# A change to a kernel

A Trainium2 kernel in raw Bass. Each change is traced through the code before it is run; then its result is given, and at the end why.

## The inputs

From the reference program:

~~~python
D_MODEL = 1024
BATCH = 1
SEQ = 512
DEPTH = 2
DEC_BATCH = 8
DEC_SEQ = 1
PAST_LEN = 1024
PAGE_SIZE = 128
N_MIXERS = 2
N_CONV_LAYERS = (DEPTH + 1) // 2
N_ATTN_LAYERS = DEPTH // 2
SC_WIDTH = 3
GROUPS = ((128, 1), (512, 4), (2048, 16))
N_GROUPS = len(GROUPS)
H_SLOT = 8
HEAD_DIM = 64
ATTN_WIDTH = H_SLOT * HEAD_DIM
QKV_WIDTH = N_GROUPS * 3 * ATTN_WIDTH
N_BUCKETS = 32
MAX_DISTANCE = 2048
QB = 128
D_FF = 2816
FFN_CONV_WIDTH = 3
EPS = 1e-6
SCALE = HEAD_DIM ** -0.5
NEG = -1e30
kernel_name = 'hybrid_shortconv_dilated_swa_convffn_step'
_drawn_inputs = setup_inputs
def setup_inputs(seed: int = 0) -> dict:
    key = jax.random.key(seed)
    ks = jax.random.split(key, 24)
    def nrm(k, shape, scale):
        return scale * jax.random.normal(k, shape, jnp.float32)
    buf = [min(win, PAST_LEN) for win, _ in GROUPS]
    return {
        'x_prompt': nrm(ks[0], (BATCH, SEQ, D_MODEL), 1.0),
        'x_sample': nrm(ks[1], (DEC_BATCH, DEC_SEQ, D_MODEL), 1.0),
        'state_sc_conv': nrm(ks[2], (N_CONV_LAYERS, DEC_BATCH, SC_WIDTH - 1, D_MODEL), 1.0),
        'cache_kv_d1': nrm(ks[3], (N_ATTN_LAYERS, DEC_BATCH, buf[0], 2, H_SLOT, HEAD_DIM), 1.0),
        'cache_kv_d4': nrm(ks[4], (N_ATTN_LAYERS, DEC_BATCH, buf[1], 2, H_SLOT, HEAD_DIM), 1.0),
        'cache_kv_d16': nrm(ks[5], (N_ATTN_LAYERS, DEC_BATCH, buf[2], 2, H_SLOT, HEAD_DIM), 1.0),
        'state_ffn_conv': nrm(ks[6], (DEPTH, DEC_BATCH, FFN_CONV_WIDTH - 1, D_FF), 1.0),
        'norm_mix': 1.0 + nrm(ks[7], (DEPTH, D_MODEL), 0.02),
        'norm_ffn': 1.0 + nrm(ks[8], (DEPTH, D_MODEL), 0.02),
        'sc_w_in': nrm(ks[9], (N_CONV_LAYERS, D_MODEL, 3 * D_MODEL), D_MODEL ** -0.5),
        'sc_conv_w': nrm(ks[10], (N_CONV_LAYERS, SC_WIDTH, D_MODEL), SC_WIDTH ** -0.5),
        'sc_w_out': nrm(ks[11], (N_CONV_LAYERS, D_MODEL, D_MODEL), D_MODEL ** -0.5),
        'attn_w_qkv': nrm(ks[12], (N_ATTN_LAYERS, D_MODEL, QKV_WIDTH), D_MODEL ** -0.5),
        'attn_q_norm': 1.0 + nrm(ks[13], (N_ATTN_LAYERS, HEAD_DIM), 0.02),
        'attn_k_norm': 1.0 + nrm(ks[14], (N_ATTN_LAYERS, HEAD_DIM), 0.02),
        'attn_w_out': nrm(ks[15], (N_ATTN_LAYERS, ATTN_WIDTH, D_MODEL), ATTN_WIDTH ** -0.5),
        'rel_bias': nrm(ks[16], (N_BUCKETS, N_GROUPS * H_SLOT), 0.5),
        'ffn_w_gate': nrm(ks[17], (DEPTH, D_MODEL, D_FF), D_MODEL ** -0.5),
        'ffn_w_up': nrm(ks[18], (DEPTH, D_MODEL, D_FF), D_MODEL ** -0.5),
        'ffn_conv_w': nrm(ks[19], (DEPTH, FFN_CONV_WIDTH, D_FF), FFN_CONV_WIDTH ** -0.5),
        'ffn_conv_b': nrm(ks[20], (DEPTH, D_FF), 0.02),
        'ffn_w_down': nrm(ks[21], (DEPTH, D_FF, D_MODEL), D_FF ** -0.5),
    }
def setup_inputs(seed=0):
    import zlib
    import numpy as np
    out = dict(_drawn_inputs(seed))
    spreads = {}
    factors = {'attn_q_norm': 8.0, 'attn_k_norm': 4.128, 'ffn_conv_b': 5.049}
    for name, (base, spread) in spreads.items():
        noise = np.random.default_rng([zlib.crc32(name.encode()), seed]).standard_normal(out[name].shape)
        drawn = base * np.exp(spread * noise) if base else spread * noise
        out[name] = __import__('jax').numpy.asarray(drawn.astype(out[name].dtype))
    for name, factor in factors.items():
        out[name] = (out[name] * factor).astype(out[name].dtype)
    return out
~~~

## The kernel

This version passes the check below. Parts that the changes do not touch are left out, as marked.

~~~python
import math
from contextlib import ExitStack
import numpy as np
import concourse.bass as bass
from concourse import mybir
F32 = mybir.dt.float32
F32R = mybir.dt.float32r
ALU = mybir.AluOpType
ACT = mybir.ActivationFunctionType
AX_X = mybir.AxisListType.X
P = 128
D = 1024
DK = D // P
SEQ = 512
NS = 8
HALF = 260
HP = SEQ // 2
HS = NS // 2
FF = 2816
FK = FF // P
# ... lines 21 to 23 left out
NP_ = AW // P
# ... lines 25 to 35 left out
BIG = 3.0e38
EPS = 1e-6
SCALE = DH ** -0.5
NCLS = 4
# ... lines 40 to 46 left out
PC_MIX, PC_FFN, PC_SCW = 0, 2 * DK, 4 * DK
PC_L = (7 * DK, 7 * DK + 4 * FK)
NPC = 7 * DK + 8 * FK
# ... lines 50 to 55 left out
def bias_onehot():
    t = np.zeros((NB + 1, VW), np.float32)
    for g, off, n, top in ((0, 0, V0, SEQ - 1), (1, V0, 256, P - 1), (2, V0 + 256, 256, P - 1)):
        step = (1, 1, NCLS)[g]
# ... lines 60 to 74 left out
class Stage:
# ... lines 76 to 80 left out
    def chunk(self, it, c):
        return it * self.per_body + (self.chunk0 + c)
# ... lines 83 to 90 left out
class Chain:
    def __init__(self, eng, sem):
        self.eng, self.sem, self.base = eng, sem, 0
        self.it, self.per, self.local = 0, 0, 0
    def begin(self, it=0, per=0):
        self.it, self.per, self.local = it, per, 0
    def after(self, ins):
        ins.then_inc(self.sem, 1)
        self.local += 1
        self.eng.wait_ge(self.sem, self.it * self.per + (self.base + self.local))
# ... lines 101 to 103 left out
def build(nc, x_prompt, x_sample, state_sc, cache1, cache4, cache16, state_ffn, norm_mix, norm_ffn, sc_w_in,
# ... lines 105 to 113 left out
    with ExitStack() as ctx:
        def sb(name, shape, dt=F32):
            return ctx.enter_context(nc.sbuf_tensor(name, shape, dt))
        def sem(name):
            return ctx.enter_context(nc.semaphore(name))
        x = sb("x", [P, DK, 2, HALF])
        with ExitStack() as same:
            hh = same.enter_context(nc.sbuf_tensor("hh", [P, DK, 2, HALF], F32R))
            hl = same.enter_context(nc.sbuf_tensor("hl", [P, DK, 2, HALF], F32R))
        held = sb("held", [P, 2 * DK * 2 * HALF])
        r = sb("r", [P, 2, HALF])
        ssq = sb("ssq", [P, 2, HALF])
# ... lines 126 to 130 left out
        sv = sb("sv", [P, CO])
        sq = sv[:, 0:2 * HALF].rearrange("p (h n) -> p h n", h=2)
        y32 = sb("y32", [P, 2, HALF])
        t1 = sb("t1", [P, 2, HALF])
        params = sb("params", [P, NPC])
# ... lines 136 to 145 left out
        with ExitStack() as same:
            yh_r = same.enter_context(nc.sbuf_tensor("yh", [P, FK, 2, HALF], F32R))[:]
            yl_r = same.enter_context(nc.sbuf_tensor("yl", [P, FK, 2, HALF], F32R))[:]
        big = sb("big", [P, ACTB])
        yh = yh_r.bitcast(F32)
        NYT = NP_
# ... lines 152 to 164 left out
        pt = [attn(4 * P) for _ in range(2)]
# ... lines 166 to 177 left out
        acc = ctx.enter_context(nc.psum_tensor("acc", [P, 2, 2, 512], F32))
        M = ctx.enter_context(nc.psum_tensor("M", [P, 2, 512], F32))
        N = ctx.enter_context(nc.psum_tensor("N", [P, 2, 512], F32))
        chunk_loaded = [sem(f"chunk_loaded{s}") for s in range(4)]
        hi_done = sem("hi_done")
        split_done = sem("split_done")
        chunk_used = sem("chunk_used")
# ... lines 185 to 204 left out
        x_ready = sem("x_ready")
        h_ready = sem("h_ready")
        sq_ready = sem("sq_ready")
        hl_ready = sem("hl_ready")
        ssq_ready = sem("ssq_ready")
        ms_ready = sem("ms_ready")
        r_ready = sem("r_ready")
        u_ready = sem("u_ready")
# ... lines 213 to 237 left out
        pt_ready = sem("pt_ready")
        pt_kept = sem("pt_kept")
# ... lines 240 to 273 left out
        wo_used = sem("wo_used")
# ... lines 275 to 286 left out
        S_IN, S_OUT, S_GU0, S_DN0, S_QKV, S_WO, S_GU1, S_DN1 = stages
# ... lines 288 to 308 left out
        B0, B1 = acc[:, 1, 0], acc[:, 1, 1]
        OUT = slice(2 * P, 3 * P)
        wo_h = yh_r[:, NYT:NYT + 2].rearrange("p f h n -> p (f h n)")[:, 0:DK * P].rearrange("p (m n) -> p m n", m=DK)
        wo_l = yl_r[:, NYT:NYT + 2].rearrange("p f h n -> p (f h n)")[:, 0:DK * P].rearrange("p (m n) -> p m n", m=DK)
# ... lines 313 to 320 left out
        ytok = big[:, 0:4 * D].rearrange("p (s n) -> p s n", s=4)
        xs_c = big[:, 4 * D:4 * D + DK * NS].rearrange("p (k n) -> p k n", k=DK)
        ys_tok = big[0:NS, 5 * D:6 * D]
        OUT_ALL = 16 * (2 + 2 * 5 + 2 * NG + 9)
        PIECE = ((0, 1), (0, 2), (1, 1), (0, 3), (1, 2), (0, 4), (1, 4), (0, 6))
        def x_bank(m):
            return (M[:, 0], M[:, 1], N[:, 0], N[:, 1])[m % 4].rearrange("p (h n) -> p h n", h=2)
        def x_square(m):
# ... lines 329 to 334 stand in the diff
        @block.sync
        def _(sp):
            def load(st, it, c, w, k0, k1, col):
                g = st.chunk(it, c)
                sp.wait_ge(split_done, g + 1)
                sp.dma_start(wraw[:, c % 4, 0:k1 - k0, :], w[:, k0:k1, bass.ds(col, P)]) \
                    .then_inc(chunk_loaded[c % 4], 16)
            w = kmajor(sc_w_in[0])
# ... lines 343 to 544 left out
        def _(pool):
# ... lines 546 to 571 left out
        GAIN = (PC_MIX, PC_FFN, PC_MIX + DK, PC_FFN + DK)
# ... lines 573 to 580 left out
        def prompt(a):
            return a[:, :, 0:HP]
        def sample(a):
            return a[:, :, HP:HALF]
        u_prompt = u[:, 2:2 + SEQ].rearrange("p (h n) -> p h n", h=2)
        u_rows = u[:, 2 + SEQ:CW].rearrange("p (b w) -> p b w", w=3)
        u_new = u_rows[:, :, 2].rearrange("p (h n) -> p h n", h=2)
# ... lines 588 to 597 left out
        def _(act):
            ch = Chain(act, act_chain)
# ... lines 600 to 609 left out
            def step(st, it, c, last=False):
                g = st.chunk(it, c)
                act.wait_ge(chunk_used, g + 1)
                if last and c >= st.per_body - 2:
                    return
                for di, cc in ahead(st, c):
                    split_hi(st, it + di, cc)
            def gained(norm, m, n):
                act.wait_ge(x_ready, n + 1)
                c = GAIN[norm]
                if norm != 3:
                    act.wait_ge(ssq_ready, n + 1)
                nc.scalar.activation(hh[:, bass.ds(m, 1)], x[:, bass.ds(m, 1)], ACT.Copy,
                                     scale=params[:, bass.ds(m + c, 1)]).then_inc(h_ready, 1)
                if norm == 3:
                    act.wait_ge(ssq_ready, n + 1)
                nc.scalar.activation(sq, x[:, bass.ds(m, 1)].rearrange("p o h n -> p (o h) n"),
                                     ACT.Square).then_inc(sq_ready, 1)
# ... lines 628 to 631 left out
            def conv_act(v, f, hist, keep, nk, wcol, bcol):
# ... lines 633 to 638 left out
                if bcol is None:
                    nc.scalar.activation(cv[:], u[:, 0:CO], ACT.Copy,
                                         scale=params[:, bass.ds(f + wcol, 1)]).then_inc(c0_ready, 1)
                else:
                    nc.scalar.activation(cv[:], u[:, 0:CO], ACT.Identity, bias=params[:, bass.ds(f + bcol, 1)],
                                         scale=params[:, bass.ds(f + wcol, 1)]).then_inc(c0_ready, 1)
                k = newh[:, 0:18 * nk].rearrange("p (x f) -> p x f", f=nk)[:, :, bass.ds(f, 1)]
                nc.scalar.activation(k[:, 0:16].rearrange("p (b w) o -> p b (w o)", w=2), u_rows[:, :, 1:3], ACT.Copy)
                nc.scalar.activation(k[:, 16:18].rearrange("p w o -> p (w o)"), u[:, SEQ:SEQ + 2],
                                     ACT.Copy).then_inc(rows_kept, 1)
            def y_hi(n, slot):
                act.wait_ge(y_ready, n + 1)
                nc.scalar.activation(yh_r[:, bass.ds(slot, 1)].rearrange("p o h n -> p (o h) n"), y32[:],
                                     ACT.Copy).then_inc(yh_ready, 1)
            nc.scalar.preload_act_table_set("natural_log_exp_and_others")
            act.wait_ge(params_ready, 1)
            def x_high(m):
                act.wait_ge(xt_ready, m + 1)
                nc.scalar.activation(hh[:, m, :, 0:HP], x_bank(m), ACT.Copy,
                                     scale=params[:, PC_MIX + m:PC_MIX + m + 1]).then_inc(h_ready, 1)
            def x_copy(m):
                act.wait_ge(hl_ready, m + 1)
                nc.scalar.activation(x[:, m, :, 0:HP], x_bank(m), ACT.Copy).then_inc(x_odd, 1)
            x_high(0)
            act.wait_ge(chunk_loaded[0], 16)
            nc.scalar.activation(wh[0][:, 0:DK // 2], wraw[:, 0, 0:DK // 2], ACT.Copy).then_inc(hi_first, 1)
            x_high(1)
            nc.scalar.activation(wh[0][:, DK // 2:DK], wraw[:, 0, DK // 2:DK], ACT.Copy).then_inc(hi_done, 1)
# ... lines 667 to 677 left out
            for m in range(DK):
                if m >= 2:
                    act.wait_ge(ssq_ready, m)
# ... lines 681 to 684 left out
                nc.scalar.activation(x_square(m), x[:, m], ACT.Square).then_inc(sq_ready, 1)
# ... lines 686 to 688 left out
            for v in range(DK):
                it, j = v // 4, v % 4
                for c in range(3):
                    if v or c:
                        step(S_IN, it, 3 * j + c)
                if v == 0:
                    act.wait_ge(params_ready, 2)
                conv_act(v, v, hist_sc, newh, DK, PC_SCW, None)
                y_hi(v, v)
            ch.end()
            def ffn(layer, gu, dn, norm, v0, y0, x0, next_norm):
                nc.scalar.preload_act_table(ACT.Silu)
                pc = PC_L[layer]
                def gates(it, opened):
# ... lines 703 to 714 stand in the diff
                with act.Fori(layer, FK // 2) as it:
                    gates(it, False)
                ch.end(FK // 2)
                rows_out(layer)
                def down(it, last):
                    for c in range(12):
                        step(dn, it, c, last)
                        if c % 3 == 2 and next_norm is not None:
                            m = it * 4 + c // 3
                            gained(next_norm, m, m + x0)
# ... lines 725 to 758 left out
            ch.begin()
            rms(1)
            ch.end()
            act.wait_ge(vec_out, 48)
            ffn(0, S_GU0, S_DN0, 1, DK, DK, 2 * DK, 2)
            ch.begin()
            def exp_unit(n, h2):
                act.wait_ge(neg_ready, 2 * n + h2 + 1)
                nc.scalar.activation(lg[h2], lg[h2], ACT.Exp, bias=small[:, 8 * h2 + 1:8 * h2 + 2], scale=-1.0,
                                     accum_out=small[:, 8 * h2 + 2:8 * h2 + 3]).then_inc(e_ready, 1)
# ... lines 769 to 778 stand in the diff
                    act.wait_ge(norm_ready, q)
                ch.after(nc.scalar.activation(inv, N[:, :, 0:HALF], ACT.Ln, bias=small[:, 7:8]))
                nc.scalar.activation(inv, inv, ACT.Exp, scale=-0.5).then_inc(inv_ready, 1)
            def squares(q):
                act.wait_ge(qk_ready, q + 1)
                nc.scalar.activation(sq, qk_t[:, q % 2, :].rearrange("p (h n) -> p h n", h=2),
                                     ACT.Square).then_inc(qsq_ready, 1)
            def keep_kv(p, g):
# ... lines 787 to 789 left out
                nc.scalar.activation(kv_tok[:, p % 2, g].rearrange("p t k d -> p k t d"),
                                     N[:].rearrange("p k (t d) -> p k t d", t=4), ACT.Copy).then_inc(kv_kept, 1)
            def keep_queries(ps, bank):
# ... lines 793 to 795 left out
                nc.scalar.activation(row_q[:], bank[0:NG * NS, 0:P], ACT.Copy).then_inc(rowq_kept, 1)
            def pair_y(pair):
                act.wait_ge(o_kept, pair * NCLS + NCLS)
                dst = yh_r[:, pair, :, 0:HP]
                nc.scalar.activation(dst, o32[:].rearrange("p h n -> p (h n)")[:, 0:SEQ]
                                     .rearrange("p (h n) -> p h n", h=2), ACT.Copy).then_inc(yh_ready, 1)
            def sample_exp(ps):
                act.wait_ge(samp_m, ps + 1)
                nc.scalar.activation(se, sl, ACT.Exp, bias=small[0:W, 4:5], scale=-1.0,
                                     accum_out=small[0:W, 5:6]).then_inc(samp_e, 1)
            def keep_values(ps):
                act.wait_ge(samp_v, ps + 1)
                nc.scalar.activation(samp_out, B0[:, 0:2 * P], ACT.Copy).then_inc(samp_o, 1)
            def sample_y(ps):
                act.wait_ge(samp_t, ps + 1)
                for h2 in range(2):
                    s = slice(h2 * DH, h2 * DH + DH)
                    last = nc.scalar.activation(yh_r[s, ps, :, HP:HALF], sample_rows(s, h2), ACT.Copy)
                last.then_inc(ys_hi, 1)
# ... lines 815 to 840 left out
            p, n0 = NP_ - 1, (NP_ - 1) * NCLS
# ... lines 842 to 844 left out
            sample_y(p - 1)
            pair_y(p - 1)
            keep_kv(p, 2)
            for j in range(NCLS - 1):
                exp_unit(n0 + j, 0)
                step(S_WO, 0, 2 * j)
                exp_unit(n0 + j, 1)
                scale_unit(n0 + j)
                step(S_WO, 0, 2 * j + 1)
                pt_copies(n0 + j, N)
# ... lines 855 to 873 stand in the diff
            ffn(1, S_GU1, S_DN1, 3, DK + FK, DK + FK, 4 * DK, None)
            for i in (0, 1, 3, 5, None, 7):
                if i is None:
                    act.wait_ge(fin_ts, 1)
                    nc.scalar.activation(ys_tok[:, 0:D // 2], M[0:NS, 0, :], ACT.Copy).then_inc(fin_act, 1)
                else:
                    t, h2 = i % 4, i // 4
                    act.wait_ge(fin_t, i + 1)
                    nc.scalar.activation(ytok[:, t, h2 * D // 2:(h2 + 1) * D // 2], piece_bank(i),
                                         ACT.Copy).then_inc(fin_act, 1)
        @block.vector
        def _(dve):
            V = nc.vector
            ch = Chain(dve, dve_chain)
            def split_lo(st, it, c):
                dve.wait_ge(hi_done, st.chunk(it, c) + 1)
                k = split_tiles(st, it, c)
                V.tensor_tensor(wl[c % 2][:, 0:k], wraw[:, c % 4, 0:k], wh[c % 2][:, 0:k].bitcast(F32),
                                ALU.subtract).then_inc(split_done, 1)
            def splits(st, it, c, last=False):
                if last and c >= st.per_body - 2:
                    return
                for di, cc in ahead(st, c):
                    split_lo(st, it + di, cc)
            def gained(norm, m, n, last=False):
                hm = hh[:, bass.ds(m, 1)].rearrange("p o h n -> p (o h) n").bitcast(F32)
                xm = x[:, bass.ds(m, 1)].rearrange("p o h n -> p (o h) n")
                dve.wait_ge(h_ready, n + 1)
                V.scalar_tensor_tensor(out=hl[:, bass.ds(m, 1)].rearrange("p o h n -> p (o h) n"), in0=xm,
                                       scalar=params[:, bass.ds(m + GAIN[norm], 1)], in1=hm,
                                       op0=ALU.mult, op1=ALU.subtract).then_inc(hl_ready, 1)
                dve.wait_ge(sq_ready, n + 1)
                dve.wait_ge(ssq_ready, n + 1)
                V.tensor_tensor(ssq[:], ssq[:], sq, ALU.add).then_inc(ssq_ready, 1)
# ... lines 908 to 916 stand in the diff
                dve.wait_ge(chunk_used, st.chunk(it, c) + 1)
                V.tensor_tensor(xm, acc[:, par, :, 0:HALF], xm, ALU.add).then_inc(x_ready, 1)
                dve.wait_ge(x_ready, n + 1)
                dve.sem_inc(acc_free, 1)
            def taps(v, f, w1, w2):
                dve.wait_ge(c0_ready, v + 1)
                ch.after(V.scalar_tensor_tensor(out=cv[:], in0=u[:, 1:1 + CO], scalar=params[:, bass.ds(f + w1, 1)],
                                                in1=cv[:], op0=ALU.mult, op1=ALU.add))
                V.scalar_tensor_tensor(out=cv[:], in0=u[:, 2:2 + CO], scalar=params[:, bass.ds(f + w2, 1)],
                                       in1=cv[:], op0=ALU.mult, op1=ALU.add).then_inc(conv_done, 1)
            def y_lo(n, slot):
                dve.wait_ge(yh_ready, n + 1)
                V.tensor_tensor(yl_r[:, bass.ds(slot, 1)].rearrange("p o h n -> p (o h) n"), y32[:],
                                yh[:, bass.ds(slot, 1)].rearrange("p o h n -> p (o h) n"),
                                ALU.subtract).then_inc(yl_ready, 1)
                dve.wait_ge(yl_ready, n + 1)
            V.memset(small[:, 0:1], 0.0).then_inc(split_done, 4)
# ... lines 934 to 936 left out
            V.memset(ssq[:], 0.0).then_inc(ssq_ready, 1)
            V.memset(small[:, 6:7], 0.0).then_inc(acc_free, 2)
            dve.wait_ge(setup_t, 1)
            V.tensor_copy(params[:, 0:2 * DK], acc[:, 1, 0, 0:2 * DK]).then_inc(params_ready, 1)
            dve.wait_ge(setup_t, 2)
            V.tensor_copy(x[:, :, :, HP:HALF],
                          N[:, 1, 64:64 + DK * NS].rearrange("p (m h n) -> p m h n", m=DK, h=2)).then_inc(rows_split, 1)
# ... lines 944 to 946 left out
            V.tensor_tensor(gained_rows.rearrange("p m h n -> p m (h n)"),
                            N[:, 1, 64:64 + DK * NS].rearrange("p (m n) -> p m n", m=DK),
                            params[:, PC_MIX:PC_MIX + DK].rearrange("p (m o) -> p m o", o=1).to_broadcast([P, DK, NS]),
                            ALU.mult).then_inc(rows_split, 1)
            dve.wait_ge(rows_split, 2)
            V.tensor_copy(hh[:, :, :, HP:HALF], gained_rows).then_inc(rows_split, 1)
            dve.wait_ge(rows_split, 3)
            V.tensor_tensor(hl[:, :, :, HP:HALF], gained_rows, hh[:, :, :, HP:HALF].bitcast(F32),
                            ALU.subtract).then_inc(rows_split, 1)
            def x_low(m):
                dve.wait_ge(h_ready, m + 1)
                V.scalar_tensor_tensor(out=hl[:, m, :, 0:HP], in0=x_bank(m),
                                       scalar=params[:, PC_MIX + m:PC_MIX + m + 1],
                                       in1=hh[:, m, :, 0:HP].bitcast(F32), op0=ALU.mult,
                                       op1=ALU.subtract).then_inc(hl_ready, 1)
            def x_copy(m):
                V.tensor_copy(x[:, m, :, 0:HP], x_bank(m)).then_inc(x_even, 1)
            x_low(0)
            dve.wait_ge(hi_first, 1)
            V.tensor_tensor(wl[0][:, 0:DK // 2], wraw[:, 0, 0:DK // 2], wh[0][:, 0:DK // 2].bitcast(F32),
                            ALU.subtract).then_inc(lo_first, 1)
# ... lines 968 to 970 left out
            V.tensor_tensor(wl[0][:, DK // 2:DK], wraw[:, 0, DK // 2:DK], wh[0][:, DK // 2:DK].bitcast(F32),
                            ALU.subtract).then_inc(split_done, 1)
# ... lines 973 to 995 left out
            for v in range(DK):
                it, j = v // 4, v % 4
                for c, dst in enumerate((bb[:], cc_[:], xx)):
# ... lines 999 to 1001 left out
                    V.tensor_tensor(dst, src[:, :, 0:HALF], r[:], ALU.mult).then_inc(acc_free, 1)
# ... lines 1003 to 1014 left out
                V.tensor_tensor(u_new, sample(cc_), sample(xx), ALU.mult).then_inc(u_ready, 1)
                dve.wait_ge(u_ready, v + 1)
# ... lines 1017 to 1020 left out
                dve.sem_inc(y_ready, 1)
# ... lines 1022 to 1028 left out
            V.tensor_scalar(gq[:, 0:1], gq[:, 0:1], SCALE, None, ALU.mult).then_inc(gain_ready, 1)
            def rows_flush(n):
                dve.wait_ge(rows_t, n + 1)
                if n == 0:
                    V.tensor_copy(newh_tok[:, 0:P], N[:, 1, 0:P])
                    V.tensor_copy(newh_tok[0:16, P:2 * P], N[0:16, 1, P:2 * P]).then_inc(rows_tok, 1)
                else:
                    dve.wait_ge(out_done, 16 * (2 if n == 1 else 7 + 2 * NG))
                    nt = 18 * FK // 4
                    V.tensor_copy(newh_tok[0:nt, :], N[0:nt, 1, :]).then_inc(rows_tok, 1)
            for m in range(DK):
# ... lines 1040 to 1043 left out
                if m == 1:
                    rows_flush(0)
                    dve.wait_ge(vec_mm, 1)
                    for j in range(3):
                        last = V.tensor_copy(vec_sb_t[j], M[QB * j:QB * j + H, 0, :])
                    last.then_inc(vec_sb, 1)
            ch.begin()
            rms(1)
            ch.end()
            def ffn(layer, gu, dn, v0, x0, next_norm, rows_n):
                pc = PC_L[layer]
                def gates(it, opened):
                    ch.begin(it, 6)
                    for i in range(2):
# ... lines 1058 to 1078 stand in the diff
                with dve.Fori(layer, FK // 2) as it:
                    gates(it, False)
                ch.end(FK // 2)
                rows_flush(rows_n)
                def down(it, last):
                    for c in range(12):
                        if c % 3 < 2:
                            dve.wait_ge(chunk_used, dn.chunk(it, c) + 1)
                            splits(dn, it, c, last)
# ... lines 1088 to 1103 left out
            def unit_o(n, bank):
                dve.wait_ge(o_ready, n + 1)
                dst = o32[:].rearrange("p h n -> p (h n)")[:, 0:SEQ].rearrange("p (i c) -> p i c", c=NCLS)
                V.tensor_copy(dst[:, :, n % NCLS], bank[:, OUT]).then_inc(o_kept, 1)
            def unit_max(n, h2):
# ... lines 1109 to 1112 left out
                V.tensor_tensor_reduce(out=lg[h2].rearrange("p (x n) -> p x n", x=2),
                                       in0=M[:, h2, :].rearrange("p (x n) -> p x n", x=2), in1=bias,
                                       scale=-1.0, scalar=BIG, op0=ALU.add, op1=ALU.min,
                                       accum_out=small[:, o + 1:o + 2]).then_inc(neg_ready, 1)
            def unit_scale(n):
                dve.wait_ge(e_ready, 2 * n + 1)
                ch.after(V.reciprocal(small[:, 3:4], small[:, 2:3]))
                V.tensor_scalar(lg[0], lg[0], small[:, 3:4], None, ALU.mult).then_inc(p_ready0, 1)
# ... lines 1121 to 1125 left out
            def tile_out(cc):
                p, c = divmod(cc, 9)
                g = c // 3
                dve.wait_ge(chunk_used, S_QKV.chunk(0, cc) + 1)
# ... lines 1130 to 1176 left out
            def pair_y(pair):
                dve.wait_ge(yh_ready, pair + (DK + FK + 1))
                V.tensor_tensor(yl_r[:, pair, :, 0:HP], o32[:].rearrange("p h n -> p (h n)")[:, 0:SEQ]
                                .rearrange("p (h n) -> p h n", h=2), yh[:, pair, :, 0:HP],
                                ALU.subtract).then_inc(yl_ready, 1)
# ... lines 1182 to 1208 left out
            def sample_pts(ps, bank):
                dve.wait_ge(samp_pt, ps + 1)
                t = bank[:, 0:NG * W].rearrange("p (g m) -> p g m", g=NG)
                V.tensor_copy(pts[:, 0:2, 0:W], t[:, 0:2])
                V.tensor_copy(pts[0:SK[2], 2, 0:W], t[0:SK[2], 2]).then_inc(samp_pts, 1)
            def sample_y(ps):
                dve.wait_ge(ys_hi, ps + 1)
                for h2 in range(2):
                    s = slice(h2 * DH, h2 * DH + DH)
                    last = V.tensor_tensor(yl_r[s, ps, :, HP:HALF], sample_rows(s, h2), yh[s, ps, :, HP:HALF],
                                           ALU.subtract)
                last.then_inc(ys_lo, 1)
# ... lines 1221 to 1270 left out
            def part_residual(m):
                xm = x[:, m]
                dve.wait_ge(chunk_used, S_WO.chunk(0, m) + 1)
                V.tensor_tensor(xm, acc[:, 0, :, 0:HALF], xm, ALU.add).then_inc(acc_free, 1)
            p, n0 = NP_ - 1, (NP_ - 1) * NCLS
# ... lines 1276 to 1281 left out
            for j in range(NCLS - 1):
# ... lines 1283 to 1293 left out
                part_residual(2 * j + 1)
                splits(S_WO, 0, 2 * j + 1)
                key_products(p, j)
                key_sums(p, j)
            unit_max(n0 + 3, 0)
            unit_max(n0 + 3, 1)
            unit_scale(n0 + 3)
            unit_inv(n0 + 3)
            part_residual(6)
# ... lines 1303 to 1329 stand in the diff
            for j in range(2):
                last = V.tensor_copy(xs_c[:, :, j * HS:(j + 1) * HS], x[:, :, j, HP:HALF])
            last.then_inc(fin_xs, 1)
            for i in (2, 4, None, 6):
                if i is None:
                    dve.wait_ge(fin_ts, 1)
                    V.tensor_copy(ys_tok[:, D // 2:D], M[0:NS, 1, :]).then_inc(fin_dve, 1)
                else:
# ... lines 1338 to 1341 left out
        def _(pe):
            T = nc.tensor
# ... lines 1344 to 1346 left out
            def products(st, it, c, par, nk, xh, xl, k0, first, last, inserts=None, free_d=2):
                g = st.chunk(it, c)
                pe.wait_ge(split_done, g + 5)
                for k in range(nk):
                    if inserts and k in inserts:
                        inserts[k]()
                    for n, (w, a) in enumerate(((wh, xh), (wh, xl), (wl, xh))):
                        for h2 in range(2):
                            ins = T.matmul(acc[:, par, h2, 0:HALF], w[c % 2][:, k, :], a[:, k0 + k, h2, :],
                                           start=(first and k == 0 and n == 0),
                                           stop=(last and k == nk - 1 and n == 2))
                ins.then_inc(chunk_used, 1)
            def free_acc(st, it, t, d=2):
                pe.wait_ge(acc_free, st.tile(it, t) + (3 - d))
            def mean_square(norm):
                pe.wait_ge(ssq_ready, (norm + 1) * DK + 1)
                for h2 in range(2):
                    ins = T.matmul(N[:, h2, 0:HALF], rms_ones[:], ssq[:, h2, :], start=True, stop=True)
                ins.then_inc(ms_ready, 1)
            def first_chunk(norm):
                def at(k):
                    pe.wait_ge(hl_ready, norm * DK + k + 1)
                    if k == DK - 1:
                        mean_square(norm)
                return {k: (lambda k=k: at(k)) for k in range(DK)}
            def k_step(dst, c, k, xh, xl, first, last):
                for n, (w, a) in enumerate(((wh, xh), (wh, xl), (wl, xh))):
                    for h2 in range(2):
                        ins = T.matmul(dst[:, h2, 0:HALF], w[c % 2][:, k, :], a[:, k, h2, :],
                                       start=(first and n == 0), stop=(last and n == 2))
                return ins
# ... lines 1378 to 1435 left out
            for k in range(DK):
                if k == 4:
                    mean_square(0)
                if k == 6:
                    pe.wait_ge(ms_ready, 2)
# ... lines 1441 to 1451 left out
            ins.then_inc(chunk_used, 1)
# ... lines 1453 to 1465 left out
            for c in range(2):
                free_acc(S_OUT, 0, c)
                pe.wait_ge(split_done, S_OUT.chunk(0, c) + 5)
# ... lines 1469 to 1471 left out
            for c in range(2):
                k_step(acc[:, c], c, DK - 1, yh_r, yl_r, False, True).then_inc(chunk_used, 1)
# ... lines 1474 to 1476 left out
            transpose(N[0:16, 1, P:2 * P], newh[:, P:P + 16]).then_inc(rows_t, 1)
            pe.wait_ge(rb_in, 32)
            pe.wait_ge(gain_ready, 1)
            for g, j, lo, w in ((0, 0, 0, 512), (0, 1, 512, 512), (1, 2, V0, 256), (2, 2, V0 + 256, 256)):
                ins = T.matmul(M[QB * j:QB * j + H, 0, lo % 512:lo % 512 + w], rb[:, g * H:(g + 1) * H],
                               hotb[:, lo:lo + w], start=True, stop=True)
            ins.then_inc(vec_mm, 1)
            for c in range(2, 4):
                free_acc(S_OUT, 0, c)
                products(S_OUT, 0, c, c % 2, DK, yh_r, yl_r, 0, True, True)
            for c in range(4):
                free_acc(S_OUT, 1, c)
                products(S_OUT, 1, c, c % 2, DK, yh_r, yl_r, 0, True, True)
# ... lines 1490 to 1499 stand in the diff
                pe.wait_ge(rows_kept, DK + (layer + 1) * FK + 1)
                nt = 18 * FK // 4
                for j in range(4):
                    ins = transpose(N[0:nt, 1, j * P:(j + 1) * P], newh[:, j * nt:(j + 1) * nt])
                ins.then_inc(rows_t, 1)
                with pe.Fori(0, 2) as it:
                    for c in range(12):
                        k0, k1 = DN_CUT[c % 3]
# ... lines 1508 to 1514 left out
                        products(dn, it, c, (c // 3) % 2, k1 - k0, yh_r, yl_r, k0, c % 3 == 0, c % 3 == 2, waits)
                pe.wait_ge(rows_tok, layer + 2)
            ffn(0, S_GU0, S_DN0, DK, 1)
            def unit_logits(n):
                k, cls = qka[:, (n // NCLS) % 2], n % NCLS
                heads = (slice(0, DH), slice(DH, P))
                if n <= (NP_ - 1) * NCLS:
                    if n:
                        pe.wait_ge(pt_kept, 2 * n)
# ... lines 1524 to 1536 left out
            def unit_transpose(n, bank):
                for h2 in range(2):
# ... lines 1539 to 1541 left out
                    ins.then_inc(pt_ready, 1)
            def unit_values(n):
                cls = n % NCLS
                v = kv_tok[:, (n // NCLS) % 2, :, :, 1]
                if n:
                    pe.wait_ge(o_kept, n)
                pe.wait_ge(pt_kept, 2 * n + 2)
                heads = (slice(0, DH), slice(DH, P))
                for i in (1, 2):
                    for h2, s in enumerate(heads):
                        T.matmul(B1[s, OUT], v[:, i, cls, s], pt[h2][:, (i + 1) * P:(i + 2) * P],
                                 start=(i == 1), stop=False)
                for t in range(4):
                    for h2, s in enumerate(heads):
                        if t == 0:
                            lo, hi, e = 0, 2 * QB, pt[h2][:, P:P + 2 * QB]
                        elif t < 3:
                            lo, hi = QB * t, QB * (t + 2)
                            e = pt[h2][:, lo:lo + 2 * (P + QB)].rearrange("p (x n) -> p x n", x=2)[:, :, 0:QB]
                        else:
                            lo, hi, e = QB * t, P, pt[h2][:, QB * t:P]
                        ins = T.matmul(B1[s, OUT][:, lo:hi], v[:, 0, t, s], e, start=False, stop=(t == 3))
                ins.then_inc(o_ready, 1)
# ... lines 1565 to 1594 left out
            def sample_probs(ps, bank):
                pe.wait_ge(samp_p, ps + 1)
                for g in range(NG):
                    n = SK[g]
                    ins = transpose(bank[0:n, g * W:(g + 1) * W], se[:, SCOL[g]:SCOL[g] + n])
                ins.then_inc(samp_pt, 1)
            def sample_values(ps):
                pe.wait_ge(samp_pts, ps + 1)
                if ps < NP_ - 1:
                    pe.wait_ge(skv_in[1], 80 * ps + 80)
                    pe.wait_ge(skv_in[2], 32 * ps + 32)
                    pe.wait_ge(skv_in[0], 80 * ps + 80)
                else:
                    pe.wait_ge(last_v_in, 16 * 4)
                for i in range(2):
                    for g in range(NG):
                        for t in range(4):
                            ins = T.matmul(B0[QB * t:QB * t + QB, i * P:i * P + P], pts[0:SK[g], g, :],
                                           sval(ps, g)[0:SK[g], 4 * i + t, :], start=(g == 0), stop=(g == NG - 1))
                ins.then_inc(samp_v, 1)
# ... lines 1615 to 1671 left out
            def part_products(m, inserts=None):
                free_acc(S_WO, 0, m, 1)
                products(S_WO, 0, m, 0, NP_ - 1, yh_r, yl_r, 0, True, True, inserts)
            p, n0 = NP_ - 1, (NP_ - 1) * NCLS
# ... lines 1676 to 1691 left out
            for j in range(NCLS - 1):
                unit_transpose(n0 + j, N)
                unit_logits(n0 + j + 1)
                part_products(2 * j + 2)
                if j == 2:
                    pe.wait_ge(row_kept, NP_)
                    sample_logits(p, B0)
                unit_values(n0 + j)
# ... lines 1700 to 1738 stand in the diff
            for i in range(8):
                if i == 4:
                    pe.wait_ge(x_ready, 5 * DK)
                if i == 6:
                    pe.wait_ge(fin_act, 2)
                    pe.wait_ge(fin_xs, 1)
                    for k in range(DK):
                        ins = transpose(M[0:NS, k // 4, (k % 4) * P:(k % 4 + 1) * P], xs_c[:, k, :])
# ... lines 1747 to 1775 left out
~~~

## The check

Each version is built for the chip and then run in the instruction-level simulator with its race detector on. The run must end, and the outputs must be finite and agree with the reference within bounds. A version can fail by a data race, a semaphore race, a deadlock, NaN or inf, wrong values, a read of memory that it has not written, or a refusal by the build. The simulator fills memory that was never written with NaN and refuses most reads of bytes that still belong to an earlier tile.

## Change 1, to the kernel above

~~~diff
--- before.py
+++ after.py
@@ -329,6 +329,9 @@
             return (t1[:], sq)[m % 2] if m else ssq[:]
         def sample_rows(s, h2):
             return B0[s, 2 * P + h2:4 * P:QB + 2].rearrange("p (h n) -> p h n", h=2)
+        def wo_bank(m):
+            return (M, N, acc[:, 1], M, N, M, N, M)[m]
+        WO_FREED = (None, None, None, 0, 1, 3, 4, 5)
         def piece_bank(i):
             return (M[:, 0], M[:, 1], N[:, 0], N[:, 1], acc[:, 0, 0], acc[:, 0, 1], acc[:, 1, 0], acc[:, 1, 1])[i]
         block = ctx.enter_context(nc.Block())
@@ -703,12 +706,15 @@
                     ch.begin(it, 2)
                     for i in range(2):
                         f = it * 2 + i
-                        if i or not opened:
+                        if not opened:
                             step(gu, it, 2 * i)
                         conv_act(f + v0, f, hist_ffn[:, layer], newh, FK, pc, pc + 3 * FK)
                         act.wait_ge(conv_done, f + (v0 + 2))
                         nc.scalar.activation(sv[:], cv[:], ACT.Silu).then_inc(silu_ready, 1)
-                        step(gu, it, 2 * i + 1)
+                        if not opened or i:
+                            step(gu, it, 2 * i + 1)
+                        else:
+                            step(gu, it, 2)
                         y_hi(f + y0, f)
                 if layer:
                     gates(0, True)
@@ -769,10 +775,12 @@
             def scale_unit(n):
                 act.wait_ge(inv_sum, n + 1)
                 nc.scalar.activation(lg[1], lg[1], ACT.Copy, scale=small[:, 11:12]).then_inc(p_ready1, 1)
+            def pt_copy(n, bank, h2):
+                act.wait_ge(pt_ready, 2 * n + h2 + 1)
+                nc.scalar.activation(pt[h2], bank[:, h2, :], ACT.Copy).then_inc(pt_kept, 1)
             def pt_copies(n, bank):
                 for h2 in range(2):
-                    act.wait_ge(pt_ready, 2 * n + h2 + 1)
-                    nc.scalar.activation(pt[h2], bank[:, h2, :], ACT.Copy).then_inc(pt_kept, 1)
+                    pt_copy(n, bank, h2)
             def head_rms(q):
                 act.wait_ge(qms_ready, q + 1)
                 if q:
@@ -855,19 +863,36 @@
             exp_unit(n0 + 3, 0)
             exp_unit(n0 + 3, 1)
             scale_unit(n0 + 3)
+            pt_copy(n0 + 3, N, 0)
+            sample_exp(p)
+            pt_copy(n0 + 3, N, 1)
             step(S_WO, 0, 6)
-            sample_exp(p)
-            pt_copies(n0 + 3, N)
             act.wait_ge(wo3_in, 16)
             nc.scalar.activation(wo_h, wo_raw, ACT.Copy).then_inc(wo3_hi, 1)
+            pair_y(p)
             keep_values(p)
+            sample_y(p)
             step(S_WO, 0, 7)
-            pair_y(p)
-            sample_y(p)
             ch.end()
-            for m in range(DK):
-                gained(3, m, m + 3 * DK)
+            def last_high(m):
+                act.wait_ge(x_ready, m + (3 * DK + 1))
+                nc.scalar.activation(hh[:, m], x[:, m], ACT.Copy,
+                                     scale=params[:, GAIN[3] + m:GAIN[3] + m + 1]).then_inc(h_ready, 1)
+            def last_square(m):
+                if m >= 3:
+                    act.wait_ge(ssq_ready, 3 * DK + m - 1)
+                nc.scalar.activation(x_square(m), x[:, m], ACT.Square).then_inc(sq_ready, 1)
+            last_high(0)
+            for m in range(1, 4):
+                last_high(m)
+                last_square(m - 1)
+            for m in range(4, DK):
+                last_high(m)
+            last_square(3)
             step(S_GU1, 0, 0)
+            for m in range(4, DK):
+                last_square(m)
+            step(S_GU1, 0, 1)
             ch.begin()
             rms(3)
             ch.end()
@@ -908,9 +933,8 @@
             def rms(norm):
                 dve.wait_ge(ms_ready, 2 * norm + 1)
                 V.tensor_scalar(r[:], N[:, :, 0:HALF], EPS, None, ALU.add).then_inc(ms_ready, 1)
-                if norm == 3:
-                    splits(S_GU1, 0, 0)
-                ch.after(V.memset(ssq[:], 0.0))
+                if norm < 2:
+                    ch.after(V.memset(ssq[:], 0.0))
                 dve.wait_ge(r_ready, norm + 1)
             def residual(st, it, c, par, m, n):
                 xm = x[:, bass.ds(m, 1)].rearrange("p o h n -> p (o h) n")
@@ -1058,21 +1082,25 @@
                         f = it * 2 + i
                         dve.wait_ge(chunk_used, gu.chunk(it, 2 * i) + 1)
                         dve.wait_ge(rows_kept, f + (v0 + 1))
-                        V.tensor_tensor(u_prompt, acc[:, 0, :, 0:HP], prompt(r), ALU.mult)
-                        V.tensor_tensor(u_new, acc[:, 0, :, HP:HALF], sample(r), ALU.mult).then_inc(u_ready, 1)
+                        gate, up = (M, N) if opened and i else (acc[:, 0], acc[:, 1])
+                        V.tensor_tensor(u_prompt, gate[:, :, 0:HP], prompt(r), ALU.mult)
+                        V.tensor_tensor(u_new, gate[:, :, HP:HALF], sample(r), ALU.mult).then_inc(u_ready, 1)
                         dve.wait_ge(u_ready, f + (v0 + 1))
                         dve.sem_inc(acc_free, 1)
-                        if i or not opened:
+                        if not opened:
                             splits(gu, it, 2 * i)
                         taps(f + v0, f, pc + FK, pc + 2 * FK)
+                        if opened and i == 0:
+                            splits(gu, it, 2)
                         dve.wait_ge(silu_ready, f + (layer * FK + 1))
                         V.tensor_tensor(prompt(t1), conv_prompt(sv), prompt(r), ALU.mult)
                         ch.after(V.tensor_tensor(sample(t1), conv_rows(sv), sample(r), ALU.mult))
                         dve.wait_ge(chunk_used, gu.chunk(it, 2 * i + 1) + 1)
-                        ch.after(V.tensor_tensor(y32[:], acc[:, 1, :, 0:HALF], t1[:], ALU.mult))
+                        ch.after(V.tensor_tensor(y32[:], up[:, :, 0:HALF], t1[:], ALU.mult))
                         dve.sem_inc(acc_free, 1)
                         dve.sem_inc(y_ready, 1)
-                        splits(gu, it, 2 * i + 1)
+                        if i or not opened:
+                            splits(gu, it, 2 * i + 1)
                         y_lo(f + v0 + YOFF[layer], f)
                 if layer:
                     gates(0, True)
@@ -1303,27 +1331,45 @@
             sample_max(p, B0)
             unit_o(n0 + 2, B1)
             sample_norm(p)
+            sample_pts(p, B0)
             splits(S_WO, 0, 6)
-            sample_pts(p, B0)
-            part_residual(7)
+            unit_o(n0 + 3, B1)
             dve.wait_ge(wo3_hi, 1)
             dve.wait_ge(kv_out, 16 * 9 * p)
             V.tensor_tensor(wo_l, wo_raw, wo_h.bitcast(F32), ALU.subtract).then_inc(wo3_lo, 1)
-            unit_o(n0 + 3, B1)
             pair_y(p)
-            splits(S_WO, 0, 7)
+            part_residual(7)
             sample_y(p)
             def last_residual(m):
                 if m == 0:
                     dve.wait_ge(acc_free, S_WO.tile(0, DK) + 2)
                 dve.wait_ge(wo_used, m + 1)
-                V.tensor_tensor(x[:, m], (M, N)[m % 2][:, :, 0:HALF], x[:, m], ALU.add).then_inc(x_ready, 1)
+                V.tensor_tensor(x[:, m], wo_bank(m)[:, :, 0:HALF], x[:, m], ALU.add).then_inc(x_ready, 1)
+            def last_low(m):
+                dve.wait_ge(x_ready, m + (3 * DK + 1))
+                dve.wait_ge(h_ready, m + (3 * DK + 1))
+                V.scalar_tensor_tensor(out=hl[:, m], in0=x[:, m], scalar=params[:, GAIN[3] + m:GAIN[3] + m + 1],
+                                       in1=hh[:, m].bitcast(F32), op0=ALU.mult,
+                                       op1=ALU.subtract).then_inc(hl_ready, 1)
+            def last_sum(m):
+                dve.wait_ge(sq_ready, m + (3 * DK + 1))
+                dve.wait_ge(ssq_ready, m + (3 * DK + 1))
+                if m:
+                    V.tensor_tensor(ssq[:], ssq[:], x_square(m), ALU.add).then_inc(ssq_ready, 1)
+                else:
+                    dve.sem_inc(ssq_ready, 1)
             last_residual(0)
             for m in range(DK):
                 if m + 1 < DK:
                     last_residual(m + 1)
-                dve.wait_ge(x_ready, m + (3 * DK + 1))
-                gained(3, m, m + 3 * DK)
+                last_low(m)
+                if m == 1:
+                    splits(S_WO, 0, 7)
+            for m in range(DK):
+                last_sum(m)
+                if m == 3:
+                    splits(S_GU1, 0, 0)
+            splits(S_GU1, 0, 1)
             rms(3)
             ch.end()
             ffn(1, S_GU1, S_DN1, DK + FK, 4 * DK, None, 2)
@@ -1490,10 +1536,15 @@
             pe.wait_ge(rows_tok, 1)
             pe.wait_ge(vec_sb, 1)
             def ffn(layer, gu, dn, y0, norm):
-                for c in range(4) if norm is not None else (2, 3):
-                    free_acc(gu, 0, c)
-                    products(gu, 0, c, c % 2, DK, hh, hl, 0, True, True, first_chunk(norm) if c == 0 else None)
-                with pe.Fori(1, FK // 2) as it:
+                if norm is not None:
+                    for c in range(4):
+                        free_acc(gu, 0, c)
+                        products(gu, 0, c, c % 2, DK, hh, hl, 0, True, True, first_chunk(norm) if c == 0 else None)
+                else:
+                    for c in range(4):
+                        free_acc(gu, 1, c, 4 if c < 2 else 2)
+                        products(gu, 1, c, c % 2, DK, hh, hl, 0, True, True)
+                with pe.Fori(1 if norm is not None else 2, FK // 2) as it:
                     for c in range(4):
                         free_acc(gu, it, c)
                         products(gu, it, c, c % 2, DK, hh, hl, 0, True, True)
@@ -1700,39 +1751,62 @@
                 if j < 2:
                     part_products(2 * j + 3)
             unit_transpose(n0 + 3, N)
-            part_products(7, {1: lambda: sample_probs(p, B0), 2: lambda: sample_values(p)})
-            unit_values(n0 + 3)
+            def last_insert():
+                sample_probs(p, B0)
+                unit_values(n0 + 3)
+                sample_values(p)
+            part_products(7, {2: last_insert})
             sample_transpose(p)
-            for _ in range(4):
+            for _ in range(3):
                 T.matmul(N[:, 0, 0:P], ident[:], ident[:], start=True, stop=True)
+            def last_output(m):
+                if m >= 3:
+                    pe.wait_ge(x_ready, WO_FREED[m] + (3 * DK + 1))
+                for i, (w, a) in enumerate(((wo_h, yh_r), (wo_h, yl_r), (wo_l, yh_r))):
+                    for h2 in range(2):
+                        ins = T.matmul(wo_bank(m)[:, h2, 0:HALF], w[:, m, :], a[:, NP_ - 1, h2, :],
+                                       start=(i == 0), stop=(i == 2))
+                ins.then_inc(wo_used, 1)
+            def gate_step(k):
+                pe.wait_ge(hl_ready, k + (3 * DK + 1))
+                if k == 0:
+                    free_acc(S_GU1, 0, 0, 1)
+                    pe.wait_ge(split_done, S_GU1.chunk(0, 0) + 5)
+                ins = k_step(acc[:, 0], 0, k, hh, hl, k == 0, k == DK - 1)
+                if k == DK - 1:
+                    ins.then_inc(chunk_used, 1)
+            def up_step(k):
+                if k == 0:
+                    pe.wait_ge(x_ready, 2 + (3 * DK + 1))
+                    pe.wait_ge(split_done, S_GU1.chunk(0, 1) + 5)
+                ins = k_step(acc[:, 1], 1, k, hh, hl, k == 0, k == DK - 1)
+                if k == DK - 1:
+                    ins.then_inc(chunk_used, 1)
             pe.wait_ge(yl_ready, DK + FK + NP_)
             pe.wait_ge(ys_lo, NP_)
             pe.wait_ge(wo3_lo, 1)
-            free_acc(S_GU1, 0, 0, 1)
-            pe.wait_ge(split_done, S_GU1.chunk(0, 0) + 5)
-            for m in range(DK):
-                if m >= 2:
-                    pe.wait_ge(x_ready, m + (3 * DK - 1))
-                for i, (w, a) in enumerate(((wo_h, yh_r), (wo_h, yl_r), (wo_l, yh_r))):
-                    for h2 in range(2):
-                        ins = T.matmul((M, N)[m % 2][:, h2, 0:HALF], w[:, m, :], a[:, NP_ - 1, h2, :],
-                                       start=(i == 0), stop=(i == 2))
-                ins.then_inc(wo_used, 1)
-                if m >= 2:
-                    pe.wait_ge(hl_ready, m + (3 * DK - 1))
-                    k_step(acc[:, 0], 0, m - 2, hh, hl, m == 2, False)
-                if m == 5:
-                    free_acc(S_GU1, 0, 1)
-                    pe.wait_ge(split_done, S_GU1.chunk(0, 1) + 5)
-                if m >= 5:
-                    k_step(acc[:, 1], 1, m - 5, hh, hl, m == 5, False)
-            pe.wait_ge(hl_ready, 4 * DK - 1)
-            k_step(acc[:, 0], 0, DK - 2, hh, hl, False, False)
-            pe.wait_ge(hl_ready, 4 * DK)
-            k_step(acc[:, 0], 0, DK - 1, hh, hl, False, True).then_inc(chunk_used, 1)
-            mean_square(3)
-            for k in range(3, DK):
-                ins = k_step(acc[:, 1], 1, k, hh, hl, False, k == DK - 1)
+            for m in range(5):
+                last_output(m)
+            for k in range(3):
+                gate_step(k)
+                last_output(5 + k)
+            gate_step(3)
+            for k in range(4, DK):
+                up_step(k - 4)
+                gate_step(k)
+            for k in range(4, DK):
+                up_step(k)
+            pe.wait_ge(x_ready, 4 * DK)
+            pe.wait_ge(split_done, S_GU1.chunk(0, 2) + 5)
+            for k in range(DK):
+                if k == 3:
+                    mean_square(3)
+                ins = k_step(M, 0, k, hh, hl, k == 0, k == DK - 1)
+            ins.then_inc(chunk_used, 1)
+            pe.wait_ge(ms_ready, 2 * 3 + 2)
+            pe.wait_ge(split_done, S_GU1.chunk(0, 3) + 5)
+            for k in range(DK):
+                ins = k_step(N, 1, k, hh, hl, k == 0, k == DK - 1)
             ins.then_inc(chunk_used, 1)
             ffn(1, S_GU1, S_DN1, DK + FK + NP_, None)
             pe.wait_ge(x_ready, 4 * DK + 4)
~~~

### Trace

**Step 1. The hunks in order.**
- Helpers: `wo_bank(m)` maps eight outputs to M, N, acc[:, 1], M, N, M, N, M. `WO_FREED` lists earlier users of each bank.
- ACT `gates`: in the opened body the steps become 2 (i=0) and 3 (i=1).
- ACT `pt_copy` is split out of `pt_copies`.
- ACT tail: order around `sample_exp`, `pair_y`, `sample_y` changes. `gained(3, ...)` becomes `last_high` and `last_square`, with `x_square` buffers ssq, sq, t1. Steps S_GU1 0 and 1 are issued.
- DVE `rms`: the ssq memset is kept only for norm < 2.
- DVE `gates`: opened i=1 reads M and N.
- DVE tail: reordered, with `last_low` and `last_sum` added.
- PE `ffn`: layer 1 begins at it=1 with `free_acc` distance 4 for c < 2, and the loop starts at 2.
- PE tail: `last_output`, `gate_step`, `up_step`, then chunks 2 and 3 into M and N.

**Step 2. Banks of the last output.** Outputs 0, 1 and 2 take M, N and acc[:, 1]. Output 3 takes M after residual 0, output 4 takes N after residual 1, output 5 takes M after 3, output 6 takes N after 4, output 7 takes M after 5. `WO_FREED` = (.., 0, 1, 3, 4, 5) says exactly this, and `last_output` waits `x_ready` at `WO_FREED[m] + 3*DK + 1`, which the residual that reads the bank increments. `up_step(0)` writes acc[:, 1] after `x_ready` 2 + 25 = 27, so residual 2 has read it. These agree.

**Step 3. Could PE and DVE block each other in the tail?** DVE runs residual 0, then residual m+1 and low m. Residual 5 needs output 5, which sits after `gate_step(0)`, needing low 0. DVE issues low 0 after residual 1, so it exists. Output 6 follows `gate_step(1)`, which needs low 1; output 7 follows `gate_step(2)`, which needs low 2. DVE reaches low 2 after residual 3. `last_low(m)` needs high m, and ACT emits highs 0 to 7 with squares 0 to 2 between, none of which waits on ssq. DVE's `splits(S_WO, 0, 7)` at m=1 needs `hi_done` from ACT's `step(S_WO, 0, 7)`, issued before the highs. No cycle appears here. The body of `ahead` is left out, so its exact target chunks are not confirmed.

**Step 4. acc_free in layer 1.** Write T for the tile number of S_GU1 (0, 0); the passing convention is T+2 when tile T−1 and all before are consumed. The opened body increments four times. The PE waits at it=1, c=0 for `tile + (3-4)` = T+4−1 = T+3, the value after DVE reads gate acc[:, 0]. At c=1 it is T+4, after `up` acc[:, 1] was read, since `ch.after` precedes the `sem_inc`. At c=2 it is T+6+1 = T+7, meaning the it=1 gate was read from acc[:, 0]. The distances are right.

**Step 5. M and N as gate and up.** Chunk 2 goes into M after `x_ready` 4*DK = 32, so every residual has read M and N. `mean_square(3)` writes N, and chunk 3 into N waits `ms_ready` 2*3+2 = 8, which DVE's read of N increments. Chunk 3's write is ordered after the read.

**Step 6. The removed memset.** Norm 3 no longer needs ssq zeroed, because `last_square(0)` writes `x_square(0)` = ssq outright and `last_sum(0)` only increments. Norms 1 and 2 accumulate from zero thanks to the memsets at the end of `rms(0)` and `rms(1)`. The memset incremented only the local chain, whose count lives in `ch`, so no `ssq_ready` value is lost.

**Step 7. Do the squares of norm 3 reuse t1 and sq safely?** The buffers come from `(t1[:], sq)[m % 2] if m else ssq[:]`: square 1 goes to sq, 2 to t1, 3 to sq, 4 to t1. Square m may write only after `last_sum(m-2)` has read the same buffer.

Counting `ssq_ready`: `mean_square(2)` needs 3*DK+1 = 25, and `last_sum(0)` waits 0+25, so the count is 25 on entry. `last_sum(0)` makes 26, `last_sum(1)` makes 27, `last_sum(2)` makes 28. Generally `last_sum(k)` makes 3*DK+k+2, so `last_sum(m-2)` makes 3*DK+m.

The new wait is `act.wait_ge(ssq_ready, 3 * DK + m - 1)`. For m=3 this is 26, reached by `last_sum(0)`, a bare `sem_inc` that reads nothing. Square 3 then writes sq. DVE's `last_sum(1)`, `V.tensor_tensor(ssq[:], ssq[:], x_square(1), ALU.add)`, reads sq and signals 27 only at its end. For m=4 the wait is 27, while t1 is read by `last_sum(2)`, which signals 28. For m=7 it is 30, while sq's reader `last_sum(5)` signals 31. Norm 0 uses `act.wait_ge(ssq_ready, m)` with an entry count of 1, which is the sum m−2 exactly; here the wait is one lower.

**Step 8. Does anything else order square 3 behind sum 1?** ACT's previous waits are `last_high(4..7)` on `x_ready` up to 32. DVE signals those in `last_residual(7)`, issued before `last_low(6)`, `last_low(7)` and all the sums. So `x_ready` says nothing about sum 1. `last_sum(1)` waits on `sq_ready` 26, already raised by square 1. After the 26 on `ssq_ready`, both engines are released at nearly the same moment: ACT to write sq, DVE to read it. The Trainium skill's architecture overview says engines run in parallel and synchronise only through semaphores. The access is unordered on every schedule.

**Step 9. Remaining places, briefly.** The opened ACT and DVE bodies issue splits of `ahead` of chunks 2 and 3 in matching order. `unit_values` for the last unit waits `pt_kept`, which both `pt_copy` calls give before ACT's `step(S_WO, 0, 6)`. `last_insert` runs inside chunk 7's products, before its `chunk_used`, and `part_residual(7)` on DVE now follows `sample_pts` and `unit_o(n0+3)`, so it does not block that insert. ACT's `keep_values` follows `pair_y(p)`, which needs `o_kept` from that `unit_o`. No cycle is seen.

**Step 10. Weighing.** The only fault found is the `ssq_ready` threshold one short in `last_square`. The first pair met is ACT writing sq (m=3) against DVE reading sq in `last_sum(1)`, followed by t1 at m=4. If the values are disturbed too, that comes later, while the race detector should report the pair itself. The forecast is a data race.

Verdict before the run: it fails with a data race (chance of passing: 5 in 100).

### Result

The version failed with a data race.

~~~text
RaceCondition: Single-core race (core 0)
READ(sv) without proper synchronization with prior op WRITE(sv) which is Activation instruction #589, but this READ is only synchronized with Activation instructions through #588.
Prior Instruction I-1997 : ACT Activation wait:S[ssq_ready]>=26 out=[dt.float32@sv_set:[[536, 128], [1, 520]]] in=[dt.float32@x_set+1560:[[4160, 128], [1, 520]], 0, 1, 0] func=ActivationFunctionType.Square  update:S[sq_ready]++1
Current Instruction I-3837 : DVE TensorTensor wait:S[ssq_ready]>=26 out=[dt.float32@ssq_set:[[520, 128], [1, 520]]] in=[dt.float32@ssq_set:[[520, 128], [1, 520]], dt.float32@sv_set:[[536, 128], [1, 520]]] op=AluOpType.add  update:S[ssq_ready]++1
~~~

## Trying a fix

Step 7 found this. Activation #589 is `last_square(3)`, writing `sq` in `sv` after `ssq_ready` 26; the DVE TensorTensor is `last_sum(1)`, which also waits for 26 and reads `sv`. The threshold must be raised by one, covering m=3 to 7.

~~~diff
--- before.py
+++ after.py
@@ -881,5 +881,5 @@
             def last_square(m):
                 if m >= 3:
-                    act.wait_ge(ssq_ready, 3 * DK + m - 1)
+                    act.wait_ge(ssq_ready, 3 * DK + m)
                 nc.scalar.activation(x_square(m), x[:, m], ACT.Square).then_inc(sq_ready, 1)
             last_high(0)
~~~

Square m now waits for the count that `last_sum(m - 2)` gives, 27 for m=3 and 31 for m=7. No cycle arises: sums 0 to 3 need only squares 0 to 3, and square 6 needs `last_sum(4)`, whose preceding `splits(S_GU1, 0, 0)` is served by the ACT step before square 4. The remaining risk is a hidden fault in the reordered tail or the opened body, where `ahead` is not printed; a pass is the likelier outcome. Chance of passing: 88 in 100.

The patched version passed the check.

The run confirms that `3 * DK + m` closes the reported pair and that no race or deadlock hidden behind it fails this check; the patched version was not run on a chip. The patch cures the fault and adds no order beyond the needed one: each square from m=3 on waits for the sum that reads its buffer. It gives up only the unsafe overlap, and the change stays whole. The one line serves m=3 to 7, so no second place needs mending.

## Why change 1 failed

A rotating buffer may be rewritten only by a write that is ordered after its last reader. Before the change, norm 3 used the single buffer sq, and `gained` waited for `ssq_ready` at n + 1 before each square, the count given by the sum of the square before it. The two-buffer rotation allows one sum less than that, and the changed line took off two.

A chip would be exposed too: the Trainium skill's architecture overview says that engines run in parallel and meet only through semaphores, so sq could be overwritten under the add and the sum of squares come out wrong.

The trace in hindsight. The forecast was right, and by the real cause. Step 7 decided it with the count, and step 8 closed the other possible orderings; the message's pair matches both. Step 3 left open the body of `ahead`, which is not printed, and step 9's matching order of splits leans on it. The patched version's pass answers both for the simulator, along with the deadlock, bank and `acc_free` questions of steps 2 to 5.

To carry over. When a loop gets rotating scratch buffers, compute the semaphore value that the last reader of the same buffer signals on completion and compare it with the reusing writer's threshold, counting bare `sem_inc` steps and the entry value. For a compute writer and a compute reader, a lower threshold is safe only where another chain of waits or an explicit drain already orders the writer after that reader.
